# A change to a kernel

A Trainium2 kernel in Tile for eight cores. Each change is traced through the code before it is run; then its result is given, and at the end why.

## The inputs

From the reference program:

~~~python
D_MODEL = 1024
BATCH = 1
SEQ = 256
DEPTH = 2
N_DIFF_HEADS = 8
DIFF_HEAD_DIM = D_MODEL // N_DIFF_HEADS // 2
ROPE_THETA = 10000.0
Q_BLOCK = 128
D_RNN = D_MODEL
N_LRU_BLOCKS = 8
LRU_BLOCK = D_RNN // N_LRU_BLOCKS
CONV_WIDTH = 4
LRU_C = 8.0
D_FF = 2816
N_EXPERTS = 8
TOP_K = 2
D_FF_EXPERT = 3584
EXPERT_BLOCK = 256
D_PLE = 256
NORM_EPS = 1e-6
SUBLN_EPS = 1e-5
kernel_name = 'hybrid_diffattn_rglru_moe'
~~~

The reference program's inputs, by name, type and shape, before any split over the cores:

~~~text
x: bfloat16 [1, 256, 1024]
p: bfloat16 [2, 1, 256, 256]
ln_mix: bfloat16 [2, 1024]
ln_ffn: bfloat16 [2, 1024]
ln_ple: bfloat16 [2, 1024]
ln_final: bfloat16 [1024]
ple_w_proj: bfloat16 [2, 256, 1024]
ple_w_gate: bfloat16 [2, 1024, 1024]
attn_wq: bfloat16 [1, 1024, 1024]
attn_wk: bfloat16 [1, 1024, 1024]
attn_wv: bfloat16 [1, 1024, 1024]
attn_wo: bfloat16 [1, 1024, 1024]
attn_lambda_q1: bfloat16 [1, 64]
attn_lambda_k1: bfloat16 [1, 64]
attn_lambda_q2: bfloat16 [1, 64]
attn_lambda_k2: bfloat16 [1, 64]
attn_subln: bfloat16 [1, 128]
ffn_w_gate: bfloat16 [1, 1024, 2816]
ffn_w_up: bfloat16 [1, 1024, 2816]
ffn_w_down: bfloat16 [1, 2816, 1024]
lru_w_in_x: bfloat16 [1, 1024, 1024]
lru_w_in_y: bfloat16 [1, 1024, 1024]
lru_conv_w: bfloat16 [1, 4, 1024]
lru_conv_b: bfloat16 [1, 1024]
lru_gate_a_w: bfloat16 [1, 8, 128, 128]
lru_gate_a_b: bfloat16 [1, 1024]
lru_gate_x_w: bfloat16 [1, 8, 128, 128]
lru_gate_x_b: bfloat16 [1, 1024]
lru_lambda: bfloat16 [1, 1024]
lru_w_out: bfloat16 [1, 1024, 1024]
moe_w_router: bfloat16 [1, 1024, 8]
moe_w_gate: bfloat16 [1, 8, 1024, 3584]
moe_w_up: bfloat16 [1, 8, 1024, 3584]
moe_w_down: bfloat16 [1, 8, 3584, 1024]
~~~

## The kernel

This version passes the check below.

~~~python
import math
import numpy as np
import ml_dtypes
from concourse import mybir
import concourse.bass as bass
ALL = ("core_a", "core_b", "hbm")
AF = mybir.ActivationFunctionType
OP = mybir.AluOpType
AX = mybir.AxisListType
BF = mybir.dt.bfloat16
HF = mybir.dt.float16
F32 = mybir.dt.float32
I32 = mybir.dt.int32
T = 256
D = 1024
CAP = 256
NE = 8
SLOTS = 2 * T
FE = 448
PW = SLOTS + CAP
NEG = -1.0e30
def input_shard_spec():
    c2 = (None, None, ALL)
    return {
        "ln_ffn": (None, ALL), "ln_ple": (None, ALL), "ln_final": (ALL,),
        "ple_w_proj": c2, "ple_w_gate": c2,
        "attn_wq": c2, "attn_wk": c2, "attn_wv": c2, "attn_wo": c2,
        "ffn_w_gate": c2, "ffn_w_up": c2, "ffn_w_down": (None, ALL, None),
        "lru_w_in_x": c2, "lru_w_in_y": c2, "lru_conv_w": c2, "lru_conv_b": (None, ALL),
        "lru_gate_a_w": (None, ALL, None, None), "lru_gate_a_b": (None, ALL),
        "lru_gate_x_w": (None, ALL, None, None), "lru_gate_x_b": (None, ALL),
        "lru_lambda": (None, ALL), "lru_w_out": c2,
        "moe_w_router": (None, ALL, None),
        "moe_w_gate": (None, None, None, ALL), "moe_w_up": (None, None, None, ALL),
        "moe_w_down": (None, None, ALL, None),
    }
def _consts():
    p = np.arange(128)
    mask = np.where(p[None, :] <= p[:, None], 0.0, NEG).astype(np.float32)
    rot = np.zeros((128, 128), np.float32)
    for j in range(128):
        if j % 64 < 32:
            rot[j + 32, j] = -1.0
        else:
            rot[j - 32, j] = 1.0
    upper = (p[:, None] < p[None, :]).astype(np.float32)
    return np.concatenate([mask, rot, upper], axis=1).astype(ml_dtypes.bfloat16)
def _consts16():
    p = np.arange(128)
    inv = 1.0 / (10000.0 ** (np.arange(0, 64, 2, dtype=np.float64) / 64))
    ang = np.arange(T, dtype=np.float64)[None, :] * inv[p % 32][:, None]
    iota = np.broadcast_to(np.arange(SLOTS, dtype=np.float64)[None, :] - SLOTS, (128, SLOTS))
    return np.concatenate([np.eye(128), np.cos(ang), np.sin(ang), iota], axis=1).astype(np.float16)
def kernel(tc, ins, outs):
    nc = tc.nc
    act, dve, pe, pool, sp = nc.scalar, nc.vector, nc.tensor, nc.gpsimd, nc.sync
    groups = [list(range(8))]
    out = outs[0]
    id_d = nc.inline_tensor(np.eye(128, dtype=np.float32).astype(ml_dtypes.bfloat16), name="ident_table")
    const_d = nc.inline_tensor(_consts(), name="const_table")
    const16_d = nc.inline_tensor(_consts16(), name="const16_table")
    loads = []
    sync_dep = mybir.DependencyInfo(mybir.DependencyClass.Sync, mybir.DependencyReason.DATA)
    def load(dst, src, depth=4):
        i = sp.dma_start(out=dst, in_=src)
        if len(loads) >= depth:
            tc.add_manual_dep(i.ins, loads[-depth].ins.name, sync_dep, reason="load pacing")
        loads.append(i)
        return i
    def pload(dst, src):
        return act.dma_start(out=dst, in_=src)
    ET = mybir.EngineType
    with tc.sbuf_pool(name="perm", bufs=1) as perm, \
         tc.sbuf_pool(name="wgu", bufs=1) as wgu, \
         tc.psum_pool(name="psa", bufs=7) as psa, \
         tc.psum_pool(name="psw", bufs=1) as psw, \
         tc.manual_schedule(engines={ET.PE, ET.Activation, ET.DVE, ET.Pool, ET.SP}):
        def bank():
            return psa.tile([128, 512], F32, name="bank")
        def bankh(dt=HF):
            return psa.tile([128, 1024], dt, name="bank")
        early_cm = tc.sbuf_pool(name="early", bufs=1)
        early = early_cm.__enter__()
        hold = []
        def open_tmp(name):
            cm = tc.sbuf_pool(name=name, bufs=1, reuse_waits="tile")
            hold.append(cm)
            return cm.__enter__()
        def close_tmp():
            hold.pop().__exit__(None, None, None)
        tmp = open_tmp("tmp_attn")
        XAB = perm.tile([128, 2, 8, T], HF, name="XAB")
        XC = perm.tile([128, 8, T], HF, name="XC")
        SQ = [perm.tile([128, 8, 2], F32, name=f"SQ{i}") for i in range(5)]
        LG = perm.tile([128, 8, 18], F32, name="LG")
        nx = [0]
        def xbuf():
            nx[0] += 1
            return XAB[:, (nx[0] - 1) % 2]
        xin = early.tile([128, 2, D], BF, name="xin")
        ident_t = perm.tile([128, 128], BF, name="ident")
        ident = ident_t[:]
        pload(ident, id_d[:, :])
        for b in range(2):
            load(xin[:, b, :], ins["x"][0, b * 128:(b + 1) * 128, :])
        gm0 = early.tile([128, 8], BF, name="gm0")
        pload(gm0[:], ins["ln_mix"][0].rearrange("(p k) -> p k", k=8))
        prow = early.tile([15, 128], BF, name="prow")
        GM1, GF0, GF1, GP0, GP1, GFIN, GSUB, CW, CB, BA, BX, LAM = 0, 1, 2, 3, 4, 5, 6, 7, 11, 12, 13, 14
        cst = perm.tile([128, 384], BF, name="cst")
        cst16 = perm.tile([128, 640 + SLOTS], HF, name="cst16")
        def colw(pool_, nm, idx, name):
            t = pool_.tile([128, 8, 128], BF, name=name)
            load(t[:], ins[nm][idx].rearrange("(p k) f -> p k f", k=8))
            return t
        wq = colw(early, "attn_wq", 0, "wq")
        wk = colw(early, "attn_wk", 0, "wk")
        load(cst16[:, 0:640], const16_d[:, 0:640])
        load(cst[:], const_d[:, :])
        wv = colw(early, "attn_wv", 0, "wv")
        cmask = cst[:, 0:128]
        rot = cst[:, 128:256]
        upper = cst[:, 256:384]
        iota = cst16[:, 640:640 + SLOTS]
        ident16 = cst16[:, 0:128]
        cosT = cst16[:, 128:384]
        sinT = cst16[:, 384:640]
        wz = perm.tile([128, 512], HF, name="wz")
        dve.memset(wz[:], 0.0)
        wbank = psw.tile([128, 512], F32, name="wbank")
        def warm(n, src=None):
            src = wz[:] if src is None else src
            w = src.free_size()
            for _ in range(n):
                pe.matmul(wbank[:, 0:w], warmw[:], src, start=True, stop=True)
        warmw = perm.tile([128, 128], HF, name="warmw")
        dve.memset(warmw[:], 0.0)
        warm(5)
        onesb = perm.tile([128, 128], BF, name="onesb")
        dve.memset(onesb[:], 1.0)
        ones16 = perm.tile([128, 128], HF, name="ones16")
        dve.memset(ones16[:], 1.0)
        root16 = perm.tile([128, 128], HF, name="root16")
        dve.memset(root16[:], math.sqrt(D))
        onesf = perm.tile([128, 1], F32, name="onesf")
        pool.memset(onesf[:], 1.0)
        ones8 = perm.tile([128, NE], F32, name="ones8")
        pool.memset(ones8[:], 1.0)
        mhalf = perm.tile([128, 2], F32, name="mhalf")
        pool.memset(mhalf[:], -0.5)
        qtr = perm.tile([128, 1], F32, name="qtr")
        pool.memset(qtr[:], 0.25)
        qz = tmp.tile([128, 2, T], HF, name="qz")
        dve.memset(qz[:], 0.0)
        sgb = [perm.tile([128, CAP], BF, name=f"sgb{i}") for i in range(3)]
        hmb = [perm.tile([128, 4, CAP], BF, name=f"hmb{i}") for i in range(2)]
        upb = [perm.tile([128, CAP], BF, name=f"upb{i}") for i in range(3)]
        for t_ in sgb + upb + [hmb[0][:, 3, :], hmb[1][:, 3, :]]:
            dve.memset(t_[:], 0.0)
        pid = pool.partition_id()
        xo = early.tile([128, 2, 128], BF, name="xo")
        pool.dma_start(out=xo[:], in_=ins["x"][0].rearrange("(b p) f -> p b f", p=128)[:, :, bass.ds(pid * 128, 128)])
        pool.dma_start(out=prow[0:1, :], in_=ins["ln_mix"][1:2, bass.ds(pid * 128, 128)])
        lamv = early.tile([128, 4, 64], BF, name="lamv")
        for j, nm in enumerate(("attn_lambda_q1", "attn_lambda_k1", "attn_lambda_q2", "attn_lambda_k2")):
            pool.dma_start(out=lamv[:, j, :], in_=ins[nm][0].partition_broadcast(128))
        wo = colw(early, "attn_wo", 0, "wo")
        wfg = early.tile([128, 8, 352], BF, name="wfg")
        wfu = early.tile([128, 8, 352], BF, name="wfu")
        for w_, nm in ((wfg, "ffn_w_gate"), (wfu, "ffn_w_up")):
            for k0, k1 in ((0, 3), (3, 6), (6, 8)):
                load(w_[:, k0:k1, :], ins[nm][0].rearrange("(p k) f -> p k f", k=8)[:, k0:k1, :])
        wfd = early.tile([128, 3, 1024], BF, name="wfd")
        load(wfd[:, 0, :], ins["ffn_w_down"][0, 0:128, :])
        load(wfd[:, 1, :], ins["ffn_w_down"][0, 128:256, :])
        load(wfd[0:96, 2, :], ins["ffn_w_down"][0, 256:352, :])
        pin = [None, None]
        wpp = [None, None]
        wpg = [None, None]
        def load_ple(i, pool_, dp=4):
            pin[i] = pool_.tile([128, 2, 256], BF, name=f"pin{i}")
            wpp[i] = pool_.tile([128, 2, 128], BF, name=f"wpp{i}")
            wpg[i] = pool_.tile([128, 8, 128], BF, name=f"wpg{i}")
            load(pin[i][:], ins["p"][i, 0].rearrange("(b p) f -> p b f", p=128), depth=dp)
            load(wpp[i][:], ins["ple_w_proj"][i].rearrange("(p k) f -> p k f", k=2), depth=dp)
            load(wpg[i][:], ins["ple_w_gate"][i].rearrange("(p k) f -> p k f", k=8), depth=dp)
        load_ple(0, early)
        wlx = colw(early, "lru_w_in_x", 0, "wlx")
        wly = colw(early, "lru_w_in_y", 0, "wly")
        wga = early.tile([128, 128], BF, name="wga")
        load(wga[:], ins["lru_gate_a_w"][0, 0])
        wgx = early.tile([128, 128], BF, name="wgx")
        load(wgx[:], ins["lru_gate_x_w"][0, 0])
        wlo = colw(early, "lru_w_out", 0, "wlo")
        wrt = perm.tile([128, 8], BF, name="wrt")
        load(wrt[:], ins["moe_w_router"][0])
        load(cst16[:, 640:], const16_d[:, 640:])
        wDH = [perm.tile([128, D], BF, name=f"wDH{i}") for i in range(NE // 2)]
        wGU, wDF = [], []
        def load_expert(e, pool_=None, dp=4, kc=2):
            if pool_ is None:
                gu_ = wgu.tile([128, 16 * FE], BF, name="gslot", bufs=5)
                df_ = wgu.tile([128, 3, D], BF, name="dslot", bufs=5)
            else:
                gu_ = pool_.tile([128, 16 * FE], BF, name="gl")
                df_ = pool_.tile([128, 3, D], BF, name="dl")
            for a, nm in enumerate(("moe_w_gate", "moe_w_up")):
                src = ins[nm][0, e].rearrange("(p k) f -> p (k f)", k=8)
                for k0 in range(0, 8, kc):
                    load(gu_[:, (8 * a + k0) * FE:(8 * a + k0 + kc) * FE], src[:, k0 * FE:(k0 + kc) * FE], depth=dp)
            r0 = (e % 2) * 64
            load(wDH[e // 2][r0:r0 + 64, :], ins["moe_w_down"][0, e, 384:448, :], depth=dp)
            for f in range(3):
                load(df_[:, f, :], ins["moe_w_down"][0, e, f * 128:(f + 1) * 128, :], depth=dp)
            wGU.append(gu_)
            wDF.append(df_)
        for e in range(5):
            load_expert(e)
        shared = [XAB[:], XC[:]] + [t[:] for t in SQ] + [LG[:]]
        coll_cm = tc.collective(replica_groups=groups, shared_outs=shared, sems=19)
        cc = coll_cm.__enter__()
        nsem = [0]
        def exchange(dst, src, **kw):
            s = cc.sems[nsem[0]]
            nsem[0] += 1
            inc = cc.remote_dma_broadcast_einops(dst, src, remote_sem=s, **kw)
            cc.wait_inc(s, inc, acquire=[dst])
        AGP = "R (q k) t -> S (R q) k t"
        def ssq_send(h, sqdst, sc=1.0):
            sq = tmp.tile([128, T], BF, name="sq", bufs=2)
            act.activation(sq[:], h, AF.Square)
            ps = bank()
            for b in range(2):
                pe.matmul(ps[:, b:b + 1], sq[:, b * 128:(b + 1) * 128], onesb[:, 0:1], start=True, stop=True)
            sqs = tmp.tile([128, 2], F32, name="sqs", bufs=2)
            act.activation(sqs[:], ps[:, 0:2], AF.Copy, scale=sc, bias=D * 1e-6 / 8 * sc)
            exchange(sqdst[:], sqs[:], repeat="R p t -> S p R t")
        def norm_send(h, gi, sqdst, dst=None, sc=1.0):
            dst = xbuf() if dst is None else dst
            pay = tmp.tile([128, T], HF, name="pay", bufs=2)
            dve.tensor_scalar(pay[:], h, pc(gi), None, OP.mult)
            exchange(dst, pay[:], repeat=AGP, sizes=dict(q=16, k=8))
            ssq_send(h, sqdst, sc)
            return dst
        def resid(ps):
            hi = perm.tile([128, T], HF, name="rhi", bufs=2)
            lo = perm.tile([128, T], HF, name="rlo", bufs=2)
            act.copy(hi[:], ps)
            dve.tensor_tensor(lo[:], ps, hi[:], OP.subtract)
            return hi, lo
        def add_resid(ps, hl):
            for j in range(2):
                pe.matmul(ps, ident16, hl[j][:], start=(j == 0), stop=False, skip_group_check=True)
        def rstd_tok(ssq, n, eps):
            ms = tmp.tile([128, 2], F32, name="ms", bufs=2)
            dve.tensor_scalar(ms[:], ssq, 1.0 / n, eps, OP.mult, OP.add)
            rt = tmp.tile([128, 2], F32, name="rt", bufs=2)
            pool.tensor_tensor(rt[:], ms[:], mhalf[:], OP.pow)
            return rt
        def rstd_of(sqdst):
            ss = tmp.tile([128, 2], F32, name="ss", bufs=2)
            dve.tensor_reduce(ss[:], sqdst[:].rearrange("p r b -> p b r"), AX.X, OP.add)
            rt = tmp.tile([128, 2], F32, name="rt", bufs=2)
            pool.tensor_tensor(rt[:], ss[:], mhalf[:], OP.pow)
            return rt
        def rstd_ps(rt, ones):
            dg = tmp.tile([128, 2, 128], HF, name="dg", bufs=2)
            for b in range(2):
                dve.tensor_scalar(dg[:, b, :], ident16, rt[:, b:b + 1], None, OP.mult)
            ps = bank()
            pe.matmul(ps[:, 0:256], ones[:], dg[:].rearrange("p a b -> p (a b)"), start=True, stop=True)
            return ps
        def mm8(ps, w, Xb, c0=0, c1=128, start=True):
            for k in range(8):
                pe.matmul(ps, w[:, k, c0:c1], Xb[:, k, :], start=(start and k == 0), stop=(k == 7), skip_group_check=not start)
        x0 = early.tile([128, 8, T], HF, name="x0")
        ssx = tmp.tile([128, 2], F32, name="ssx")
        xsq = early.tile([128, D], BF, name="xsq")
        qp, kp = bank(), bank()
        gm0f = early.tile([128, 8], F32, name="gm0f")
        dve.tensor_copy(gm0f[:], gm0[:])
        act.activation(xsq[:], xin[:, 0, :], AF.Square, accum_out=ssx[:, 0:1])
        for b in range(2):
            tb = slice(b * 128, (b + 1) * 128)
            for k0 in (0, 4):
                xps = bankh(BF)
                for kk in range(4):
                    pe.transpose(xps[:, kk * 128:(kk + 1) * 128], xin[:, b, k0 + kk::8], ident)
                nd = 4 if k0 == 0 else 2
                dve.tensor_tensor(x0[:, k0:k0 + nd, tb], xps[:, 0:nd * 128].rearrange("p (k t) -> p k t", k=nd),
                                  gm0f[:, k0:k0 + nd].unsqueeze(2).broadcast_to([128, nd, 128]), OP.mult)
                for kk in range(nd, 4):
                    act.activation(x0[:, k0 + kk, tb], xps[:, kk * 128:(kk + 1) * 128], AF.Copy,
                                   scale=gm0f[:, k0 + kk:k0 + kk + 1])
        act.activation(xsq[:], xin[:, 1, :], AF.Square, accum_out=ssx[:, 1:2])
        rt0 = rstd_tok(ssx[:], D, 1e-6)
        qsc = tmp.tile([128, 2], F32, name="qsc")
        dve.tensor_scalar(qsc[:], rt0[:], 0.125, None, OP.mult)
        pool.dma_start(out=prow[1:3, :], in_=ins["ln_ffn"][:, :])
        pool.dma_start(out=prow[3:5, :], in_=ins["ln_ple"][:, :])
        pool.dma_start(out=prow[5:6, :], in_=ins["ln_final"][None, :])
        pool.dma_start(out=prow[6:7, :], in_=ins["attn_subln"][:, :])
        pool.dma_start(out=prow[7:11, :], in_=ins["lru_conv_w"][0])
        for j, nm in enumerate(("lru_conv_b", "lru_gate_a_b", "lru_gate_x_b", "lru_lambda")):
            pool.dma_start(out=prow[11 + j:12 + j, :], in_=ins[nm][:, :])
        for k in range(8):
            pe.matmul(qp[:, 0:256], wq[:, k, :], x0[:, k, :], start=(k == 0), stop=(k == 7))
            pe.matmul(kp[:, 0:256], wk[:, k, :], x0[:, k, :], start=(k == 0), stop=(k == 7))
        rps0 = rstd_ps(rt0, ones16)
        qkr = tmp.tile([128, 2, T], HF, name="qkr")
        act.copy(qkr[:, 0, :], qp[:, 0:256])
        act.copy(qkr[:, 1, :], kp[:, 0:256])
        rotp = bank()
        for a in range(2):
            pe.matmul(rotp[:, a * 256:(a + 1) * 256], rot, qkr[:, a, :], start=True, stop=True)
        vp = bank()
        for b in range(2):
            for k in range(8):
                pe.matmul(vp[:, b * 128:(b + 1) * 128], x0[:, k, b * 128:(b + 1) * 128], wv[:, k, :],
                          start=(k == 0), stop=(k == 7))
        lam_init = 0.8 - 0.6 * math.exp(-0.3 * 0)
        lprod = tmp.tile([128, 2, 64], F32, name="lprod")
        dve.tensor_tensor(lprod[:], lamv[:, 0::2, :], lamv[:, 1::2, :], OP.mult)
        lsum = tmp.tile([128, 2], F32, name="lsum")
        dve.tensor_reduce(lsum[:], lprod[:], AX.X, OP.add)
        lexp = tmp.tile([128, 2], F32, name="lexp")
        act.activation(lexp[:], lsum[:], AF.Exp)
        rb0 = tmp.tile([128, T], HF, name="rb0")
        act.copy(rb0[:], rps0[:, 0:256])
        t1 = tmp.tile([128, 2, T], HF, name="t1")
        dve.tensor_tensor(t1[:], qkr[:], cosT.unsqueeze(1).broadcast_to([128, 2, T]), OP.mult)
        t2 = tmp.tile([128, 2, T], HF, name="t2")
        dve.tensor_tensor(t2[:], rotp[:].rearrange("p (a t) -> p a t", a=2), sinT.unsqueeze(1).broadcast_to([128, 2, T]), OP.mult)
        dve.tensor_tensor(t1[:, 1, :], t1[:, 1, :], t2[:, 1, :], OP.add)
        ksb = tmp.tile([128, T], HF, name="ksb")
        dve.tensor_tensor(ksb[:], t1[:, 1, :], rb0[:], OP.mult)
        dve.tensor_tensor(qz[0:64, 0, :], t1[0:64, 0, :], t2[0:64, 0, :], OP.add)
        dve.tensor_tensor(qz[64:128, 1, :], t1[64:128, 0, :], t2[64:128, 0, :], OP.add)
        vsb = tmp.tile([128, 2, 128], HF, name="vsb")
        for b in range(2):
            act.activation(vsb[:, b, :], vp[:, b * 128:(b + 1) * 128], AF.Copy, scale=rt0[:, b:b + 1])
        warm(4)
        S = [None, None]
        for b in (1, 0):
            n = (b + 1) * 128
            sps = bank()
            for m in range(2):
                sl = sps[:, m * n:(m + 1) * n]
                pe.matmul(sl, qz[:, m, b * 128:(b + 1) * 128], ksb[:, 0:n], start=True, stop=False)
                pe.matmul(sl[:, b * 128:n], ident, cmask, start=False, stop=True)
            S[b] = sps
        warm(4)
        mx = tmp.tile([128, 4], F32, name="mx")
        nmx = tmp.tile([128, 4], F32, name="nmx")
        es = tmp.tile([128, 4], F32, name="es")
        er = tmp.tile([128, 4], F32, name="er")
        ee = [tmp.tile([128, 2, 128 * (b + 1)], HF, name=f"ee{b}") for b in range(2)]
        wd = [tmp.tile([128, 2, 128 * (b + 1)], HF, name=f"wd{b}") for b in range(2)]
        for b in (1, 0):
            n = (b + 1) * 128
            dve.tensor_reduce(mx[:, 2 * b:2 * b + 2], S[b][:, 0:2 * n].rearrange("p (m k) -> p m k", m=2), AX.X, OP.max)
            dve.tensor_scalar(nmx[:, 2 * b:2 * b + 2], mx[:, 2 * b:2 * b + 2], qsc[:, b:b + 1], -1.0, OP.mult, OP.mult)
            for m in range(2):
                act.activation(ee[b][:, m, :], S[b][:, m * n:(m + 1) * n], AF.Exp, bias=nmx[:, 2 * b + m:2 * b + m + 1],
                               scale=qsc[:, b:b + 1], accum_out=es[:, 2 * b + m:2 * b + m + 1])
        ets = tmp.tile([128, 3, 128], HF, name="ets")
        oss = tmp.tile([128, 2], F32, name="oss")
        osq = tmp.tile([128, 128], F32, name="osq", bufs=2)
        ops = [None, None]
        nlam = perm.tile([128, 1], F32, name="nlam")
        dve.tensor_scalar(nlam[:], lexp[:, 1:2], lexp[:, 0:1], -lam_init, OP.subtract, OP.add)
        for b in (1, 0):
            n = (b + 1) * 128
            eb = er[:, 2 * b:2 * b + 2]
            dve.reciprocal(eb, es[:, 2 * b:2 * b + 2])
            dve.tensor_scalar(wd[b][:, 1, :], ee[b][:, 1, :], er[:, 2 * b + 1:2 * b + 2], nlam[:], OP.mult, OP.mult)
            dve.scalar_tensor_tensor(wd[b][:, 0, :], ee[b][:, 0, :], er[:, 2 * b:2 * b + 1], wd[b][:, 1, :], OP.mult, OP.add)
            etp = bankh()
            for kb in range(b + 1):
                pe.transpose(etp[:, kb * 128:(kb + 1) * 128], wd[b][:, 0, kb * 128:(kb + 1) * 128], ident16)
            act.copy(ets[:, 2 - 2 * b:2 - 2 * b + b + 1, :].rearrange("p a t -> p (a t)"), etp[:, 0:n])
            ops[b] = bank()
            for kb in range(b + 1):
                pe.matmul(ops[b][:, 0:128], ets[:, 2 - 2 * b + kb, :], vsb[:, kb, :], start=(kb == 0), stop=(kb == b))
            act.activation(osq[:], ops[b][:, 0:128], AF.Square, accum_out=oss[:, b:b + 1])
        osm = tmp.tile([128, 2], F32, name="osm")
        dve.tensor_scalar(osm[:], oss[:], 128 * 1e-5, None, OP.add)
        ort = tmp.tile([128, 2], F32, name="rt", bufs=2)
        pool.tensor_tensor(ort[:], osm[:], mhalf[:], OP.pow)
        pps = bankh(BF)
        pe.transpose(pps[:, 0:15], prow[:, :], ident[0:15, 0:15])
        par = perm.tile([128, 15], F32, name="par")
        act.copy(par[:], pps[:, 0:15])
        def pc(i):
            return par[:, i:i + 1]
        onb = tmp.tile([128, 2, 128], HF, name="onb")
        otp = bankh()
        for b in (1, 0):
            dve.tensor_scalar(onb[:, b, :], ops[b][:, 0:128], ort[:, b:b + 1], None, OP.mult)
            pe.transpose(otp[:, b * 128:(b + 1) * 128], onb[:, b, :], ident16)
        gsub = perm.tile([128, 1], F32, name="gsub")
        dve.tensor_scalar(gsub[:], pc(GSUB), (1.0 - lam_init) * math.sqrt(128.0), None, OP.mult)
        opay = tmp.tile([128, T], HF, name="opay")
        dve.tensor_scalar(opay[:], otp[:, 0:256], gsub[:], None, OP.mult)
        ob = xbuf()
        exchange(ob, opay[:], repeat=AGP, sizes=dict(q=16, k=8))
        warm(9)
        h1p = bank()
        for b in range(2):
            pe.matmul(h1p[:, b * 128:(b + 1) * 128], xo[:, b, :], ident, start=(b == 0), stop=False, skip_group_check=True)
        halfI = perm.tile([128, 128], HF, name="halfI")
        dve.tensor_scalar(halfI[:], ident16, 0.5, None, OP.mult)
        spl = perm.tile([128, 1], F32, name="spl")
        act.activation(spl[:], pc(LAM), AF.Exp, scale=-1.0)
        act.activation(spl[:], spl[:], AF.Ln, bias=1.0)
        junk = perm.tile([128, 1], F32, name="junk")
        act.activation(junk[:], qtr[:], AF.Tanh)
        sp4 = perm.tile([128, 2], F32, name="sp4")
        dve.tensor_scalar(sp4[:, 0:1], spl[:], -4.0, None, OP.mult)
        hba = perm.tile([128, 2], F32, name="hba")
        dve.tensor_scalar(hba[:], par[:, BA:BA + 2], 0.5, None, OP.mult)
        dcw = perm.tile([128, 4, 128], HF, name="dcw")
        for j in range(4):
            dve.tensor_scalar(dcw[:, j, :], ident16, pc(CW + j), None, OP.mult)
        ppT = [None, None]
        pT = [None, None]
        def ple_proj(i):
            tp = bankh(BF)
            for b in range(2):
                for k in range(2):
                    pe.transpose(tp[:, k * 256 + b * 128:k * 256 + (b + 1) * 128], pin[i][:, b, k::2], ident)
            pT[i] = perm.tile([128, 512], BF, name=f"pT{i}")
            dve.tensor_scalar(pT[i][:], tp[:, 0:512], 0.5, None, OP.mult)
            ps = bank()
            for b in range(2):
                for k in range(2):
                    pe.matmul(ps[:, b * 128:(b + 1) * 128], pT[i][:, k * 256 + b * 128:k * 256 + (b + 1) * 128], wpp[i][:, k, :],
                              start=(k == 0), stop=(k == 1))
            ppT[i] = perm.tile([128, T], HF, name=f"ppT{i}")
            dve.tensor_copy(ppT[i][:], ps[:, 0:256])
        mm8(h1p[:, 0:256], wo, ob, start=False)
        h1b = norm_send(h1p[:, 0:256], GF0, SQ[1])
        r1 = resid(h1p[:, 0:256])
        warm(8)
        close_tmp()
        tmp = open_tmp("tmp_ffn")
        gus = []
        for f in range(3):
            nf = 128 if f < 2 else 96
            gu = bank()
            mm8(gu[0:nf, 0:256], wfg, h1b, f * 128, f * 128 + nf)
            mm8(gu[0:nf, 256:512], wfu, h1b, f * 128, f * 128 + nf)
            gus.append(gu)
            if f == 0:
                rp1 = rstd_ps(rstd_of(SQ[1]), root16)
                rb1 = tmp.tile([128, T], F32, name="rb", bufs=2)
                act.copy(rb1[:], rp1[:, 0:256])
        hf = tmp.tile([128, 3, T], HF, name="hf")
        dps = [bank() for _ in range(4)]
        for f in range(3):
            nf = 128 if f < 2 else 96
            gz = tmp.tile([128, 2, T], HF, name="gz", bufs=2)
            dve.tensor_tensor(gz[0:nf, 0, :], gus[f][0:nf, 0:256], rb1[0:nf, :], OP.mult)
            th = tmp.tile([128, T], HF, name="th", bufs=2)
            act.activation(th[0:nf], gz[0:nf, 0, :], AF.Tanh, scale=0.5)
            dve.tensor_tensor(gz[0:nf, 1, :], gus[f][0:nf, 256:512], rb1[0:nf, :], OP.mult)
            uz = tmp.tile([128, T], HF, name="uz", bufs=2)
            dve.tensor_tensor(uz[0:nf], gz[0:nf, 0, :], gz[0:nf, 1, :], OP.mult)
            dve.scalar_tensor_tensor(hf[0:nf, f, :], th[0:nf], 1.0, uz[0:nf], OP.add, OP.mult)
            for s in range(8):
                pe.matmul(dps[s // 2][:, (s % 2) * 256:(s % 2 + 1) * 256], wfd[0:nf, f, s * 128:(s + 1) * 128],
                          hf[0:nf, f, :], start=(f == 0 and s % 2 == 0), stop=(f == 2), skip_group_check=True)
        part = tmp.tile([128, 8, T], HF, name="part")
        for s2 in range(4):
            dst = part[:, s2 * 2:s2 * 2 + 2, :].rearrange("p a t -> p (a t)")
            if s2 % 2 == 0:
                act.copy(dst, dps[s2][:])
            else:
                dve.tensor_copy(dst, dps[s2][:])
        rsb = xbuf()
        exchange(rsb, part[:], rearrange="R p S t -> S p R t")
        ple_proj(0)
        warm(5)
        rps = bank()
        add_resid(rps[:, 0:256], r1)
        for k in range(8):
            pe.matmul(rps[:, 0:256], halfI[:], rsb[:, k, :], start=False, stop=(k == 7), skip_group_check=True)
        h2b = norm_send(rps[:, 0:256], GP0, SQ[2], sc=1.0 / 256)
        r2 = resid(rps[:, 0:256])
        warm(7)
        def ple_gate(i, hb, sqb):
            gp = bank()
            for b in range(2):
                for k in range(8):
                    pe.matmul(gp[:, b * 128:(b + 1) * 128], hb[:, k, b * 128:(b + 1) * 128], wpg[i][:, k, :],
                              start=(k == 0), stop=(k == 7))
            rt = rstd_of(sqb)
            th = tmp.tile([128, 2, 128], HF, name="pth")
            pq = tmp.tile([128, 2, 128], HF, name="pq")
            for b in range(2):
                act.activation(th[:, b, :], gp[:, b * 128:(b + 1) * 128], AF.Tanh, scale=rt[:, b:b + 1])
                dve.tensor_tensor(pq[:, b, :], th[:, b, :], ppT[i][:, b * 128:(b + 1) * 128], OP.mult)
            return pq
        h3p = bank()
        add_resid(h3p[:, 0:256], r2)
        for k in range(2):
            pe.matmul(h3p[:, 0:256], wpp[0][:, k, :], pT[0][:, k * 256:(k + 1) * 256], start=False, stop=False, skip_group_check=True)
        pq = ple_gate(0, h2b, SQ[2])
        warm(3)
        for b in range(2):
            pe.matmul(h3p[:, b * 128:(b + 1) * 128], pq[:, b, :], ident16, start=False, stop=True, skip_group_check=True)
        h3b = norm_send(h3p[:, 0:256], GM1, SQ[3])
        r3 = resid(h3p[:, 0:256])
        warm(8)
        close_tmp()
        tmp = open_tmp("tmp_lru")
        upad = tmp.tile([128, 3 + T], HF, name="upad")
        pool.memset(upad[:, 0:3], 0.0)
        up = bank()
        uyp = bank()
        mm8(up[:, 0:256], wlx, h3b)
        us = tmp.tile([128, 2, T], HF, name="us")
        act.copy(us[:, 0, :], up[:, 0:256])
        mm8(uyp[:, 0:256], wly, h3b)
        rb3 = rstd_ps(rstd_of(SQ[3]), root16)
        dve.tensor_tensor(upad[:, 3:3 + T], us[:, 0, :], rb3[:, 0:256], OP.mult)
        act.copy(us[:, 1, :], uyp[:, 0:256])
        cp = bank()
        for j in range(4):
            pe.matmul(cp[:, 0:256], dcw[:, j, :], upad[:, j:j + T], start=(j == 0), stop=(j == 3))
        zy = tmp.tile([128, T], F32, name="zy")
        dve.tensor_tensor(zy[:], us[:, 1, :], rb3[:, 0:256], OP.mult)
        ub = tmp.tile([128, T], HF, name="ub")
        act.activation(ub[:], cp[:, 0:256], AF.Identity, bias=pc(CB))
        gps = bank()
        pe.matmul(gps[:, 0:256], wga[:], ub[:], start=True, stop=True)
        pe.matmul(gps[:, 256:512], wgx[:], ub[:], start=True, stop=True)
        warm(10)
        z2 = tmp.tile([128, T], F32, name="z2")
        dve.tensor_tensor(z2[:], zy[:], zy[:], OP.mult)
        dve.tensor_scalar(z2[:], z2[:], 0.044715, 1.0, OP.mult, OP.add)
        dve.tensor_tensor(z2[:], z2[:], zy[:], OP.mult)
        uf = tmp.tile([128, T], F32, name="uf")
        dve.tensor_scalar(uf[:], cp[:, 0:256], pc(CB), None, OP.add)
        ty = tmp.tile([128, T], F32, name="ty")
        act.activation(ty[:], z2[:], AF.Tanh, scale=math.sqrt(2.0 / math.pi))
        tr_ = tmp.tile([128, 2, T], F32, name="tri")
        act.activation(tr_[:, 0, :], gps[:, 0:256], AF.Tanh, bias=hba[:, 0:1], scale=0.5)
        act.activation(tr_[:, 1, :], gps[:, 256:512], AF.Tanh, bias=hba[:, 1:2], scale=0.5)
        av = tmp.tile([128, T], F32, name="av")
        act.activation(av[:], tr_[:, 0, :], AF.Exp, bias=sp4[:, 0:1], scale=sp4[:, 0:1])
        a2 = tmp.tile([128, T], F32, name="a2")
        dve.tensor_tensor(a2[:], av[:], av[:], OP.mult)
        act.activation(a2[:], a2[:], AF.Sqrt, bias=qtr[:], scale=-0.25)
        iu = tmp.tile([128, T], F32, name="iu")
        dve.scalar_tensor_tensor(iu[:], tr_[:, 1, :], 1.0, uf[:], OP.add, OP.mult)
        yy = zy
        dve.scalar_tensor_tensor(yy[:], ty[:], 1.0, zy[:], OP.add, OP.mult)
        dve.tensor_tensor(iu[:], a2[:], iu[:], OP.mult)
        hs = z2
        dve.tensor_tensor_scan(hs[:], av[:], iu[:], 0.0, OP.mult, OP.add)
        hyp = tmp.tile([128, T], HF, name="hyp")
        dve.scalar_tensor_tensor(hyp[:], hs[:], 0.5, yy[:], OP.mult, OP.mult)
        hyb = xbuf()
        exchange(hyb, hyp[:], repeat=AGP, sizes=dict(q=16, k=8))
        warm(2, hyp[:])
        warm(8)
        h4p = bank()
        add_resid(h4p[:, 0:256], r3)
        mm8(h4p[:, 0:256], wlo, hyb, start=False)
        close_tmp()
        early_cm.__exit__(None, None, None)
        late_cm = tc.sbuf_pool(name="late", bufs=1, reuse_waits="tile")
        late = late_cm.__enter__()
        load_expert(5, late, dp=6)
        load_ple(1, late, dp=6)
        gfinb = late.tile([128, 128], BF, name="gfinb")
        load(gfinb[:], ins["ln_final"][:].partition_broadcast(128), depth=6)
        part = late.tile([128, NE, PW], HF, name="mpart")
        ytb = late.tile([128, NE, CAP], HF, name="ytb")
        load_expert(6, dp=6, kc=4)
        load_expert(7, dp=6)
        tmp = open_tmp("tmp_moe")
        hgh = tmp.tile([128, T], HF, name="hgh")
        dve.tensor_scalar(hgh[:], h4p[:, 0:256], pc(GF1), None, OP.mult)
        hgl = tmp.tile([128, T], HF, name="hgl")
        dve.scalar_tensor_tensor(hgl[:], h4p[:, 0:256], pc(GF1), hgh[:], OP.mult, OP.subtract)
        sq4 = tmp.tile([128, T], BF, name="sq4")
        act.activation(sq4[:], h4p[:, 0:256], AF.Square)
        lp = bank()
        t4 = bankh()
        for b in range(2):
            pe.transpose(t4[:, b * 128:(b + 1) * 128], hgh[:, b * 128:(b + 1) * 128], ident16)
        for b in range(2):
            pe.matmul(lp[:, b * 9 + 8:b * 9 + 9], sq4[:, b * 128:(b + 1) * 128], onesb[:, 0:1], start=(b == 0), stop=False, skip_group_check=True)
        for hx in (hgh, hgl):
            for b in range(2):
                pe.matmul(lp[:, b * 9:b * 9 + 8], hx[:, b * 128:(b + 1) * 128], wrt[:], start=False, stop=True, skip_group_check=True)
        lgs = tmp.tile([128, 18], F32, name="lgs")
        dve.tensor_copy(lgs[:], lp[:, 0:18])
        exchange(LG[:], lgs[:], repeat="R p t -> S p R t")
        dve.memset(ytb[:], 0.0)
        p4 = tmp.tile([128, T], BF, name="p4")
        E4 = [XC[:, 4 * b:4 * b + 4, :].rearrange("p a t -> p (a t)").bitcast(BF) for b in range(2)]
        for b in range(2):
            act.copy(p4[:, b * 128:(b + 1) * 128], t4[:, b * 128:(b + 1) * 128])
            exchange(E4[b].rearrange("p (r t) -> p r t", r=8), p4[:, b * 128:(b + 1) * 128], repeat="R p t -> S p R t")
        act.activation(junk[:], qtr[:], AF.Silu)
        warm(6)
        lg = tmp.tile([128, 2, 9], F32, name="lg")
        dve.tensor_reduce(lg[:].rearrange("p b e -> p (b e)"), LG[:].rearrange("p r c -> p c r"), AX.X, OP.add)
        top = tmp.tile([128, 2, 8], F32, name="top")
        for b in range(2):
            dve.max(top[:, b, :], lg[:, b, 0:8])
        msel = tmp.tile([128, 2, NE], BF, name="msel")
        dve.tensor_tensor(msel[:], lg[:, :, 0:8], top[:, :, 1:2].broadcast_to([128, 2, NE]), OP.is_ge)
        ms4 = tmp.tile([128, 2], F32, name="ms4")
        dve.tensor_scalar(ms4[:], lg[:, :, 8], 1.0 / D, 1e-6, OP.mult, OP.add)
        rt4 = tmp.tile([128, 2], F32, name="rt4")
        pool.tensor_tensor(rt4[:], ms4[:], mhalf[:], OP.pow)
        E4p = tmp.tile([128, 2, 8, 128], BF, name="E4p")
        for b in range(2):
            pool.tensor_copy(E4p[:, b], E4[b].rearrange("p (t k) -> p k t", k=8))
        mself = msel[:].rearrange("p b e -> p (b e)")
        cntp = bank()
        for b in range(2):
            pe.matmul(cntp[:, 0:NE], onesb[:], msel[:, b, :], start=(b == 0), stop=(b == 1))
        posp = bank()
        pe.matmul(posp[:, 0:2 * NE], upper, mself, start=True, stop=False)
        pe.matmul(posp[:, NE:2 * NE], onesb[:], msel[:, 0, :], start=False, stop=True)
        cnt = tmp.tile([1, NE], I32, name="cnt")
        dve.tensor_scalar(cnt[:], cntp[0:1, 0:NE], 1.0, None, OP.max)
        posm = tmp.tile([128, 2, NE], F32, name="posm")
        dve.scalar_tensor_tensor(posm[:].rearrange("p b e -> p (b e)"), mself, -float(SLOTS), posp[:, 0:2 * NE], OP.mult, OP.add)
        sels = {}
        def make_sel(e):
            t = tmp.tile([128, 2, CAP], BF, name="sel", bufs=3)
            for b in range(2):
                dve.tensor_scalar(t[:, b, :], iota[:, 0:CAP], posm[:, b, e:e + 1], rt4[:, b:b + 1], OP.is_equal, OP.mult)
            sels[e] = t
        warm(2)
        make_sel(0)
        ctot = tmp.tile([128, NE], F32, name="ctot")
        dve.tensor_copy(ctot[:], cntp[:, 0:NE])
        cinc = tmp.tile([128, NE], F32, name="cinc")
        dve.tensor_tensor_scan(cinc[:], ones8[:], ctot[:], 0.0, OP.mult, OP.add)
        cst_ = tmp.tile([128, NE], F32, name="cst_")
        dve.tensor_tensor(cst_[:], cinc[:], ctot[:], OP.subtract)
        csi = tmp.tile([1, NE], I32, name="csi")
        dve.tensor_copy(csi[:], cst_[0:1, :])
        shp = {}
        one_ = {nm: en.to_reg(1) for nm, en in (("pe", pe), ("act", act), ("dve", dve))}
        cap_ = {nm: en.to_reg(CAP) for nm, en in (("act", act), ("dve", dve))}
        two_ = {nm: en.to_reg(2) for nm, en in (("act", act), ("dve", dve))}
        why = "the table entry is clamped to 1..256 before it is stored, and no expert has more than 256 tokens"
        def regs(e, nm):
            en, et = {"pe": (pe, ET.PE), "act": (act, ET.Activation), "dve": (dve, ET.DVE)}[nm]
            n = nc.values_load(cnt[0:1, e:e + 1], engines=[et], min_val=1, max_val=CAP,
                               skip_runtime_bounds_check_because=why)
            o = one_[nm]
            r1 = en.shape_register(2 * e)
            r2 = en.shape_register(2 * e + 1)
            if nm == "pe":
                en.move_shape([r1], [[(o, n), (o, o), (o, o), (o, o)]])
            else:
                en.move_shape([r1, r2], [[(o, n), (o, o), (o, o), (o, o)], [(o, n), (cap_[nm], two_[nm]), (o, o), (o, o)]])
            shp[nm, e] = (r1, r2)
        xes = {}
        def gather(e):
            xe = tmp.tile([128, 8, CAP], BF, name="xe", bufs=2)
            r = shp["pe", e][0]
            for h in range(4):
                xp = bank()
                for rr in range(2):
                    for b in range(2):
                        R = h * 2 + rr
                        pe.matmul(xp[:, rr * CAP:(rr + 1) * CAP].shape_from_register(r), E4[b][:, R::8] if e == 0 else E4p[:, b, R, :],
                                  sels[e][:, b, :].shape_from_register(r), start=(b == 0), stop=(b == 1))
                dst = xe[:, h * 2:(h + 1) * 2, :].rearrange("p a b -> p (a b)")
                q = shp["act", e][1]
                act.activation(dst.shape_from_register(q), xp[:].shape_from_register(q), AF.Copy)
            xes[e] = xe
        nb = [0]
        def gate_up(e):
            xe, w = xes[e], wGU[e]
            r = shp["pe", e][0]
            ra, rv = shp["act", e][0], shp["dve", e][0]
            hm = hmb[e % 2]
            for f in (0, 3, 1, 2):
                ps = bank()
                sg, uu = sgb[nb[0] % 3], upb[nb[0] % 3]
                nb[0] += 1
                p0 = (e % 2) * 64
                c0 = (f * 128, f * 128) if f < 3 else (384 - p0, 320)
                sl = slice(0, 128) if f < 3 else slice(p0, p0 + 64)
                su = slice(0, 128) if f < 3 else slice(64, 128)
                for a in range(2):
                    for k in range(8):
                        o = (8 * a + k) * FE + c0[a]
                        pe.matmul(ps[:, a * CAP:(a + 1) * CAP].shape_from_register(r), w[:, o:o + 128],
                                  xe[:, k, :].shape_from_register(r), start=(k == 0), stop=(k == 7))
                act.activation(sg[sl, :].shape_from_register(ra), ps[sl, 0:CAP].shape_from_register(ra), AF.Silu)
                dve.tensor_copy(uu[sl, :].shape_from_register(rv), ps[su, CAP:2 * CAP].shape_from_register(rv))
                dve.tensor_tensor(hm[sl, f, :], uu[sl, :], sg[sl, :], OP.mult)
                if f == 0 and e + 1 < NE:
                    regs(e + 1, "pe")
                if f == 3 and e + 1 < NE:
                    gather(e + 1)
        ends = []
        def down(e):
            hm = hmb[e % 2]
            r = shp["pe", e][0]
            q = shp["act", e][1]
            last = e >= NE - 2
            if not last:
                st = pool.value_load(csi[0:1, e:e + 1], min_val=0, max_val=SLOTS)
            else:
                st = ends[e - NE + 2]
            yt = ytb if e < NE - 1 else E4p[:].rearrange("p b k c -> p (b k c)").bitcast(HF).rearrange("p (d c) -> p d c", d=NE)
            for h in range(4):
                yp = bank()
                for a in range(2):
                    dt = h * 2 + a
                    for i, f in enumerate((0, 3, 1, 2)):
                        lw = wDH[e // 2][:, dt * 128:(dt + 1) * 128] if f == 3 else wDF[e][:, f, dt * 128:(dt + 1) * 128]
                        pe.matmul(yp[:, a * CAP:(a + 1) * CAP].shape_from_register(r), lw, hm[:, f, :].shape_from_register(r),
                                  start=(i == 0), stop=(i == 3))
                act.activation(yt[:, h * 2:h * 2 + 2, :].rearrange("p a b -> p (a b)").shape_from_register(q),
                               yp[:].shape_from_register(q), AF.Copy)
                if last and h % 2 == 1:
                    dve.tensor_copy(part[:, h * 2 - 2:h * 2 + 2, bass.ds(st, CAP)], yt[:, h * 2 - 2:h * 2 + 2, :])
            if not last:
                pool.tensor_copy(part[:, :, bass.ds(st, CAP)], yt[:])
        for nm in ("pe", "act", "dve"):
            regs(0, nm)
        gather(0)
        make_sel(1)
        r4 = resid(h4p[:, 0:256])
        sgT = tmp.tile([128, 4, T], HF, name="sgT")
        sgt = [tmp.tile([128, 2, SLOTS], HF, name=f"sgt{b}") for b in range(2)]
        pr = tmp.tile([128, 2, NE], F32, name="pr")
        gpos = tmp.tile([128, 2, NE], F32, name="gpos")
        m1 = tmp.tile([128, 2, NE], F32, name="m1")
        sl1 = tmp.tile([128, 2], F32, name="sl1")
        sl2 = tmp.tile([128, 2], F32, name="sl2")
        gd = tmp.tile([128, 2, 2], F32, name="gd")
        def slots_step(e):
            if e == 1:
                dve.tensor_tensor(gpos[:], posm[:], cst_[:].unsqueeze(1).broadcast_to([128, 2, NE]), OP.add)
                dve.tensor_tensor(m1[:], lg[:, :, 0:8], top[:, :, 0:1].broadcast_to([128, 2, NE]), OP.is_ge)
                dve.tensor_tensor(pr[:], m1[:], gpos[:], OP.mult)
                dve.tensor_reduce(sl1[:], pr[:], AX.X, OP.add)
                dve.tensor_tensor(gd[:, 0, :], top[:, :, 0], top[:, :, 1], OP.subtract)
            if e == 2:
                dve.tensor_tensor(pr[:], msel[:], gpos[:], OP.mult)
                dve.tensor_tensor(gd[:, 0, :], gd[:, 0, :], rt4[:], OP.mult)
                dve.tensor_reduce(sl2[:], pr[:], AX.X, OP.add)
                act.activation(gd[:, 0, :], gd[:, 0, :], AF.Tanh, scale=0.5)
                dve.tensor_tensor(sl2[:], sl2[:], sl1[:], OP.subtract)
            if e == 3:
                dve.tensor_scalar(gd[:, 1, :], gd[:, 0, :], -0.5, 0.5, OP.mult, OP.add)
                dve.tensor_scalar(gd[:, 0, :], gd[:, 0, :], 0.5, 0.5, OP.mult, OP.add)
            if e in (3, 5):
                b = (e - 3) // 2
                dve.tensor_scalar(sgt[b][:, 0, :], iota, sl1[:, b:b + 1], gd[:, 0, b:b + 1], OP.is_equal, OP.mult)
            if e in (4, 6):
                b = (e - 4) // 2
                dve.tensor_scalar(sgt[b][:, 1, :], iota, sl2[:, b:b + 1], gd[:, 1, b:b + 1], OP.is_equal, OP.mult)
                dve.tensor_tensor(sgt[b][:, 0, :], sgt[b][:, 0, :], sgt[b][:, 1, :], OP.add)
            if e in (5, 7):
                b = (e - 5) // 2
                stp = bankh()
                for q in range(4):
                    pe.transpose(stp[:, q * 128:(q + 1) * 128], sgt[b][:, 0, q * 128:(q + 1) * 128], ident16)
                act.copy(sgT[:, :, b * 128:(b + 1) * 128], stp[:, 0:512].rearrange("p (q t) -> p q t", q=4))
        for e in range(NE):
            if e + 2 < NE:
                make_sel(e + 2)
            slots_step(e)
            if e == 5:
                ends.extend(dve.value_load(csi[0:1, i:i + 1], min_val=0, max_val=SLOTS) for i in (NE - 2, NE - 1))
            if e + 1 < NE:
                regs(e + 1, "act")
                regs(e + 1, "dve")
            gate_up(e)
            if e >= 1:
                down(e - 1)
            if e == 4:
                ple_proj(1)
        down(NE - 1)
        for h in range(2):
            exchange(XAB[:, h], part[:, :, h * 256:(h + 1) * 256], rearrange="R p S t -> S p R t")
        nx[0] = 0
        h5p = bank()
        add_resid(h5p[:, 0:256], r4)
        warm(14)
        ysl = tmp.tile([128, 4, 128], HF, name="ysl")
        ybk = [bank(), bank()]
        def collect(q):
            o = ybk[q // 2][:, (q % 2) * 128:(q % 2 + 1) * 128]
            for R in range(8):
                pe.matmul(o, XAB[:, q // 2, R, (q % 2) * 128:(q % 2 + 1) * 128], ident16, start=(R == 0), stop=(R == 7))
            if q == 1:
                act.copy(ysl[:, 0:2, :].rearrange("p a b -> p (a b)"), ybk[0][:, 0:256])
            elif q == 2:
                act.copy(ysl[:, 2, :], o)
            elif q == 3:
                dve.tensor_copy(ysl[:, 3, :], o)
        def scatter(q):
            pe.matmul(h5p[:, 0:256], ysl[:, q, :], sgT[:, q, :], start=False, stop=(q == 3), skip_group_check=True)
        collect(0)
        collect(1)
        warm(1)
        collect(2)
        scatter(0)
        scatter(1)
        collect(3)
        scatter(2)
        scatter(3)
        H5 = norm_send(h5p[:, 0:256], GP1, SQ[4], XC[:], sc=1.0 / 256)
        r5 = resid(h5p[:, 0:256])
        close_tmp()
        tmp = open_tmp("tmp_end")
        warm(5)
        h6p = [bank(), bank()]
        for b in range(2):
            o = h6p[b][:, 0:128]
            for j in range(2):
                pe.matmul(o, r5[j][:, b * 128:(b + 1) * 128], ident16, start=(j == 0), stop=False, skip_group_check=True)
            for k in range(2):
                pe.matmul(o, pT[1][:, k * 256 + b * 128:k * 256 + (b + 1) * 128], wpp[1][:, k, :], start=False, stop=False, skip_group_check=True)
        pq = ple_gate(1, H5, SQ[4])
        warm(3)
        for b in range(2):
            pe.matmul(h6p[b][:, 0:128], ident16, pq[:, b, :], start=False, stop=True, skip_group_check=True)
        sq6 = tmp.tile([128, 2], F32, name="sq6")
        jk6 = tmp.tile([128, 2, 128], BF, name="jk6")
        p6 = tmp.tile([128, 2, 128], HF, name="p6")
        E6 = XAB[:, 0].rearrange("p r t -> p (r t)").rearrange("p (b r c) -> p b r c", b=2, r=8)
        for b in range(2):
            act.activation(jk6[:, b, :], h6p[b][:, 0:128], AF.Square, scale=1.0 / math.sqrt(D), accum_out=sq6[:, b:b + 1])
            dve.tensor_tensor(p6[:, b, :], h6p[b][:, 0:128], gfinb[:], OP.mult)
        exchange(SQ[0][:], sq6[:], repeat="R p t -> S p R t")
        for b in range(2):
            exchange(E6[:, b], p6[:, b, :], repeat="R p t -> S p R t")
        ss6 = tmp.tile([128, 2], F32, name="ss6")
        dve.tensor_reduce(ss6[:], SQ[0][:].rearrange("p r b -> p b r"), AX.X, OP.add)
        dve.tensor_scalar(ss6[:], ss6[:], 1e-6, None, OP.add)
        rt6 = tmp.tile([128, 2], F32, name="rt6")
        pool.tensor_tensor(rt6[:], ss6[:], mhalf[:], OP.pow)
        for b in range(2):
            ob6 = tmp.tile([128, 8, 128], BF, name="ob6", bufs=2)
            dve.tensor_scalar(ob6[:], E6[:, b], rt6[:, b:b + 1], None, OP.mult)
            (sp, act)[b].dma_start(out=out[0, b * 128:(b + 1) * 128, :].rearrange("t (r c) -> t r c", r=8), in_=ob6[:])
        coll_cm.__exit__(None, None, None)
        close_tmp()
        late_cm.__exit__(None, None, None)
~~~

## The check

Each version is built for the chip and then run in the instruction-level simulator with its race detector on. The run must end, and the outputs must be finite and agree with the reference within bounds. A version can fail by a data race, a semaphore race, a deadlock, NaN or inf, wrong values, a read of memory that it has not written, or a refusal by the build. The simulator fills memory that was never written with NaN and refuses most reads of bytes that still belong to an earlier tile. Tile gives a tile its slot at its first write; tiles of one tag take their slots in the order in which the code first writes them, while other ready work may be reordered; a deadlock over slots is found when the kernel is built.

## Change 1, to the kernel above

~~~diff
--- before.py
+++ after.py
@@ -150,8 +150,6 @@
         pool.memset(mhalf[:], -0.5)
         qtr = perm.tile([128, 1], F32, name="qtr")
         pool.memset(qtr[:], 0.25)
-        qz = tmp.tile([128, 2, T], HF, name="qz")
-        dve.memset(qz[:], 0.0)
         sgb = [perm.tile([128, CAP], BF, name=f"sgb{i}") for i in range(3)]
         hmb = [perm.tile([128, 4, CAP], BF, name=f"hmb{i}") for i in range(2)]
         upb = [perm.tile([128, CAP], BF, name=f"upb{i}") for i in range(3)]
@@ -280,6 +278,7 @@
         gm0f = early.tile([128, 8], F32, name="gm0f")
         dve.tensor_copy(gm0f[:], gm0[:])
         act.activation(xsq[:], xin[:, 0, :], AF.Square, accum_out=ssx[:, 0:1])
+        act.activation(xsq[:], xin[:, 1, :], AF.Square, accum_out=ssx[:, 1:2])
         for b in range(2):
             tb = slice(b * 128, (b + 1) * 128)
             for k0 in (0, 4):
@@ -292,7 +291,6 @@
                 for kk in range(nd, 4):
                     act.activation(x0[:, k0 + kk, tb], xps[:, kk * 128:(kk + 1) * 128], AF.Copy,
                                    scale=gm0f[:, k0 + kk:k0 + kk + 1])
-        act.activation(xsq[:], xin[:, 1, :], AF.Square, accum_out=ssx[:, 1:2])
         rt0 = rstd_tok(ssx[:], D, 1e-6)
         qsc = tmp.tile([128, 2], F32, name="qsc")
         dve.tensor_scalar(qsc[:], rt0[:], 0.125, None, OP.mult)
@@ -334,8 +332,8 @@
         dve.tensor_tensor(t1[:, 1, :], t1[:, 1, :], t2[:, 1, :], OP.add)
         ksb = tmp.tile([128, T], HF, name="ksb")
         dve.tensor_tensor(ksb[:], t1[:, 1, :], rb0[:], OP.mult)
-        dve.tensor_tensor(qz[0:64, 0, :], t1[0:64, 0, :], t2[0:64, 0, :], OP.add)
-        dve.tensor_tensor(qz[64:128, 1, :], t1[64:128, 0, :], t2[64:128, 0, :], OP.add)
+        qz = tmp.tile([128, T], HF, name="qz")
+        dve.tensor_tensor(qz[:], t1[:, 0, :], t2[:, 0, :], OP.add)
         vsb = tmp.tile([128, 2, 128], HF, name="vsb")
         for b in range(2):
             act.activation(vsb[:, b, :], vp[:, b * 128:(b + 1) * 128], AF.Copy, scale=rt0[:, b:b + 1])
@@ -346,7 +344,7 @@
             sps = bank()
             for m in range(2):
                 sl = sps[:, m * n:(m + 1) * n]
-                pe.matmul(sl, qz[:, m, b * 128:(b + 1) * 128], ksb[:, 0:n], start=True, stop=False)
+                pe.matmul(sl, qz[m * 64:(m + 1) * 64, b * 128:(b + 1) * 128], ksb[m * 64:(m + 1) * 64, 0:n], start=True, stop=False)
                 pe.matmul(sl[:, b * 128:n], ident, cmask, start=False, stop=True)
             S[b] = sps
         warm(4)
~~~

### Trace

1. The diff by hunks.
 - Hunk 1 drops the `tmp` tile `qz` of [128, 2, T] fp16 and its DVE memset.
 - Hunk 2 puts the ACT Square of `xin[:, 1, :]` (writes `xsq`, `ssx[:, 1:2]`) right after that of `xin[:, 0, :]`.
 - Hunk 3 removes that Square from behind the transpose loop.
 - Hunk 4 creates `qz` as [128, T] fp16 after `ksb` and fills it with one add of `t1[:, 0, :]` and `t2[:, 0, :]` in place of two half adds.
 - Hunk 5 makes the score matmul contract 64 partitions, `m*64:(m+1)*64` of `qz` and `ksb`, into the same PSUM slices `sl`.

2. Hunk 1: does anything still need the zeros? The old layout had head 0 in rows 0-63 of plane 0 and head 1 in rows 64-127 of plane 1, zeros elsewhere. The printed readers of `qz` are the two score matmuls only, and both are rewritten. No semaphore is handled by hand for the memset. The tile shrinks from 1024 to 512 bytes per partition, so space does not grow.

3. Hunks 2 and 3: who writes the inputs? `xin[:, b, :]` comes from two early `load` calls on SP; loads are paced only on earlier loads, never on ACT work, so ACT waiting for block 1 before the block 0 copies of `x0` cannot close a cycle. `ssx` is a `tmp` tile made just above. `xsq` is overwritten by two ACT instructions as before, and nobody reads it. `rt0 = rstd_tok(ssx[:], ...)` still follows both.

4. Could the later ACT copies starve the banks? `qp`, `kp` and four `xps` make six of seven banks before `rstd_ps` and `rotp`. The copies that release `xps` wait on transposes and `gm0f`, and the transposes wait on `xin` and `ident`. Nothing there waits on work behind the Square, so only time is lost.

5. Hunk 4: every byte of `qz`? `t1` is written whole by the `cosT` multiply and `t2` whole by the `sinT` multiply. The later add in place touches `t1[:, 1, :]` only. The new add reads plane 0 of both, [128, 256] each, and writes all 128 x 256 of `qz`. Both SBUF inputs start at partition 0, so the mixed-quadrant hazard does not arise. Rows 0-63 and 64-127 get the same sums as before.

6. Hunk 5: shapes. For b=1, n=256: m=0 has lhsT `qz[0:64, 128:256]` (K=64, M=128) and rhs `ksb[0:64, 0:256]`, output `sps[:, 0:256]`. m=1 uses rows 64-127 and `sps[:, 256:512]`. For b=0, n=128: `qz[.., 0:128]`, `ksb[.., 0:128]`, outputs `[:, 0:128]` and `[:, 128:256]`. Both operands start at 0 or at 64, which the Trainium skill's TensorE page allows as row tile starts. The omitted products were zeros, so values agree.

7. Accumulation bits: m=0 starts, the mask matmul adds into `sl[:, b * 128:n]`, whose bits that start has just set. The start of m=1 clears the bank's bits after the m=0 group has finished; the data stay. For b=1 the columns 0-127 of each slice receive no mask, as before.

8. Do two row tiles now write one bank at once? The Trainium skill's PSUM page warns that TensorE writes from different row tiles of one tiling mode into one bank collide, and queue order alone is not enough there. The bank `sps` gets: K=64 on rows 0-63, K=128 `ident`/`cmask`, K=64 on rows 64-127, K=128 again. The two K=64 matmuls are never neighbours. The mask matmul between them occupies rows 0-127, so it shares rows with the first and the third; array rows in use cannot be given to the next one early, and matmuls start and complete in program order. The line `pe.matmul(sl[:, b * 128:n], ident, cmask, start=False, stop=True)` thus separates the pair. How strictly the race detector treats a 64-row tile beside a full one is not printed, which leaves some doubt.

9. Across iterations: b=1 ends with a full matmul and b=0 takes another bank. `warm(4)` on either side writes `wbank`. Readers of `S[b]` on DVE and ACT are unchanged.

10. Weighing: no certain fault was found. The riskiest new access is the rows 64-127 matmul into the bank that the rows 0-63 matmul just wrote, closed by the full-height mask matmul between them. If it fails, a PSUM conflict is the likeliest form. The forecast is a pass.

Verdict before the run: it passes the check (chance of passing: 79 in 100).

### Result

The version failed with a data race.

~~~text
concourse.bass_interp.WorkerRaceCondition: Worker process crashed during simulation: 1 (exit code 1), 2 (exit code 1), 3 (exit code 1), 4 (exit code 1), 5 (exit code 1), 6 (exit code 1), 7 (exit code 1), 8 (exit code 1)
Worker 1 raised bass_rust.PsumBankConflict: PSUM bank conflict (core 0): PE WRITE(bank_420) and the earlier PE WRITE(bank_420) both use PSUM bank 6, partitions 0-31, and nothing orders them: the earlier instruction is PE instruction #122 and engine PE is only synchronized with PE instructions through #80. PSUM collision: two Tensor Engine matmuls from different row tiles (stationary operands at SBUF partitions 0 and 64, tiling mode 64x128) write the same PSUM bank quadrant (partitions 0-127 and 0-127) without ordering. The PE array runs different row tiles of one tiling mode concurrently; on t [cut]
Prior Instruction I-421 :  PE Matmult out=[dt.float32@bank_420_set:[[512, 128], [1, 256]]] in=[dt.float16@ksb_409_set:[[256, 64], [1, 256]], dt.float16@qz_411_set+128:[[256, 64], [1, 128]]] start_tensor_calc=True stop_tensor_calc=False tile_size=(64, 128) tile_position=(0, 0) ldweights=False  layer=timed_kernel
Current Instruction I-423 :  PE Matmult out=[dt.float32@bank_420_set+256:[[512, 128], [1, 256]]] in=[dt.float16@ksb_409_set+16384:[[256, 64], [1, 256]], dt.float16@qz_411_set+16512:[[256, 64], [1, 128]]] start_tensor_calc=True stop_tensor_calc=False tile_size=(64, 128) tile_position=(64, 0) ldweights=False  layer=timed_kernel
Prior Instruction Traceback:
File "kernel.py", line 347, in kernel
pe.matmul(sl, qz[m * 64:(m + 1) * 64, b * 128:(b + 1) * 128], ksb[m * 64:(m + 1) * 64, 0:n], start=True, stop=False)
~~~

## Trying a fix

The message is a PSUM conflict on `bank_420`, bank 6, instructions I-421 and I-423. Both are the score matmul, for b=1: m=0 reads `qz` and `ksb` from partition 0 into columns 0-255, m=1 reads them from partition 64 into columns 256-511 of the same `sps`. Hunk 5's line `qz[m * 64:(m + 1) * 64, ...]` made them different row tiles of mode 64x128; before, both used all rows. The earlier one is PE #122 and PE is synchronized with itself only through #80. Step 8 saw the pair and wrongly trusted the mask matmul between them: the detector does not count it as an order. The message is cut after that. The b=0 turn repeats the slip. Disjoint columns do not help, so each row tile needs its own bank. A wait between them would be by hand; separate tiles also keep the 64-row contraction.

~~~diff
--- before.py
+++ after.py
@@ -342,7 +342,7 @@
         for b in (1, 0):
             n = (b + 1) * 128
-            sps = bank()
+            sps = [bank(), bank()]
             for m in range(2):
-                sl = sps[:, m * n:(m + 1) * n]
+                sl = sps[m][:, 0:n]
                 pe.matmul(sl, qz[m * 64:(m + 1) * 64, b * 128:(b + 1) * 128], ksb[m * 64:(m + 1) * 64, 0:n], start=True, stop=False)
                 pe.matmul(sl[:, b * 128:n], ident, cmask, start=False, stop=True)
@@ -357,8 +357,9 @@
         for b in (1, 0):
             n = (b + 1) * 128
-            dve.tensor_reduce(mx[:, 2 * b:2 * b + 2], S[b][:, 0:2 * n].rearrange("p (m k) -> p m k", m=2), AX.X, OP.max)
+            for m in range(2):
+                dve.tensor_reduce(mx[:, 2 * b + m:2 * b + m + 1], S[b][m][:, 0:n].unsqueeze(1), AX.X, OP.max)
             dve.tensor_scalar(nmx[:, 2 * b:2 * b + 2], mx[:, 2 * b:2 * b + 2], qsc[:, b:b + 1], -1.0, OP.mult, OP.mult)
             for m in range(2):
-                act.activation(ee[b][:, m, :], S[b][:, m * n:(m + 1) * n], AF.Exp, bias=nmx[:, 2 * b + m:2 * b + m + 1],
+                act.activation(ee[b][:, m, :], S[b][m][:, 0:n], AF.Exp, bias=nmx[:, 2 * b + m:2 * b + m + 1],
                                scale=qsc[:, b:b + 1], accum_out=es[:, 2 * b + m:2 * b + m + 1])
         ets = tmp.tile([128, 3, 128], HF, name="ets")
~~~

Each score bank now receives one 64-row tile and one full mask matmul, a pair the detector let through before I-423. Four score banks are live at once instead of two, of seven; `rotp`, `vp` and the earlier banks are released by reads written before, and the scores by reads written before `etp`, so no slot cycle closes. The split reduction fills all four columns of `mx`. A remaining risk is the detector's view of a half tile beside the mask; a pass is forecast. Chance of passing: 90 in 100.

The patched version passed the check.

The pass confirms that one bank per row tile clears the conflict for both values of `b`; the patched version was not run on a chip. It cures the fault: the two row tiles no longer share a bank, and the 64-row contraction, the smaller `qz` and the moved Square all stay. It gives up two more of the seven banks and splits one reduction per `b` into two.

## Why change 1 failed

The Trainium skill's PSUM page says that different row tiles may not access one bank at the same time and leaves the ordering to software. Before the change the zeros in `qz` let both matmuls contract all 128 partitions, so there was a single row tile. The page measured such pairs as error 1004 or wrong sums; whether the 128-row matmul between them keeps this pair apart on silicon was not run.

The trace in hindsight. Step 8 went wrong. It found the right hazard and the right bank, then closed it with "The mask matmul between them occupies rows 0-127, so it shares rows with the first and the third". That a full-height matmul separates two row tiles was assumed, and the detector does not count it as an order. The step also leaned on matmuls completing in program order, although it had itself noted that queue order alone is not enough there.

The printed code showed enough: one `bank()` per `b`, `m` selecting rows 0 or 64, and no wait on another engine between the two writes. Between row tiles that write one bank, an order that no wait or explicit drain gives should have stayed open.

Step 9's remark that `b` = 0 takes another bank is right, yet that bank holds the same kind of pair, which the step did not name. Step 10 repeats the error of step 8 when it calls the access "closed by the full-height mask matmul between them". Step 4 holds.

To carry over. When a matmul's contraction is split into row tiles at partitions 0 and 64, check that the row tiles write different PSUM banks, or that a wait or an explicit drain orders their writes to the same quadrant of one bank; disjoint columns, queue order or an intervening full-height matmul do not satisfy the checker.
